# A change to a kernel

A Trainium2 kernel in raw Bass. Each change is traced through the code before it is run; then its result is given, and at the end why.

## The inputs

From the reference program:

~~~python
D_MODEL = 1024
BATCH = 1
SEQ = 256
DEPTH = 2
HEAD_DIM = 64
ATT_WIDTH = D_MODEL // 2
ATT_HEADS = ATT_WIDTH // HEAD_DIM
SG_WIDTH = D_MODEL // 4
SG_GROUPS = 4
SG_GROUP_DIM = SG_WIDTH // SG_GROUPS
CONV_WIDTH = D_MODEL // 4
MIX_WIDTH = ATT_WIDTH + SG_WIDTH + CONV_WIDTH
Q_OFF = 0
K_OFF = Q_OFF + ATT_WIDTH
V_OFF = K_OFF + ATT_WIDTH
SGU_OFF = V_OFF + ATT_WIDTH
SGV_OFF = SGU_OFF + SG_WIDTH
CA_OFF = SGV_OFF + SG_WIDTH
CG_OFF = CA_OFF + CONV_WIDTH
IN_COLS = CG_OFF + CONV_WIDTH
MOBA_BLOCK = 256
MOBA_TOPK = 3
Q_CHUNK = 128
SG_CHUNK = 128
CONV_TAPS = 31
ROPE_THETA = 10000.0
N_EXPERTS = 16
N_EXPERT_GROUPS = 4
EXPERTS_PER_GROUP = N_EXPERTS // N_EXPERT_GROUPS
TOP_K = 2
D_EXPERT = D_MODEL // 2
LN_EPS = 1e-5
NEG = -1e30
DEEPNORM_ALPHA = (2.0 * DEPTH) ** 0.25
DEEPNORM_BETA = (8.0 * DEPTH) ** -0.25
kernel_name = "hymba_moba_gmlp_conformer_grouped_moe"
_drawn_inputs = setup_inputs
def setup_inputs(seed: int = 0) -> dict:
    key = jax.random.key(seed)
    ks = jax.random.split(key, 24)
    f32 = jnp.float32
    nrm = lambda k, shape, sc: jax.random.normal(k, shape, f32) * sc
    gain = lambda k, shape: 1.0 + 0.02 * jax.random.normal(k, shape, f32)
    return {
        "x": jax.random.normal(ks[0], (BATCH, SEQ, D_MODEL), f32),
        "ln_in_g": gain(ks[1], (D_MODEL,)),
        "ln_in_b": nrm(ks[2], (D_MODEL,), 0.02),
        "w_in": nrm(ks[3], (DEPTH, D_MODEL, IN_COLS), D_MODEL ** -0.5),
        "w_out": nrm(ks[4], (DEPTH, MIX_WIDTH, D_MODEL), MIX_WIDTH ** -0.5 * DEEPNORM_BETA),
        "sg_ln_g": gain(ks[5], (DEPTH, SG_WIDTH)),
        "sg_ln_b": nrm(ks[6], (DEPTH, SG_WIDTH), 0.02),
        "sg_w": nrm(ks[7], (DEPTH, SG_GROUPS, SG_CHUNK, SG_CHUNK), SG_CHUNK ** -0.5),
        "sg_b": gain(ks[8], (DEPTH, SG_GROUPS, SG_CHUNK)),
        "conv_w": nrm(ks[9], (DEPTH, CONV_TAPS, CONV_WIDTH), CONV_TAPS ** -0.5),
        "conv_b": nrm(ks[10], (DEPTH, CONV_WIDTH), 0.02),
        "conv_ln_g": gain(ks[11], (DEPTH, CONV_WIDTH)),
        "conv_ln_b": nrm(ks[12], (DEPTH, CONV_WIDTH), 0.02),
        "ln_mix_g": gain(ks[13], (DEPTH, D_MODEL)),
        "ln_mix_b": nrm(ks[14], (DEPTH, D_MODEL), 0.02),
        "w_router": nrm(ks[15], (D_MODEL, N_EXPERTS), D_MODEL ** -0.5),
        "router_bias": nrm(ks[16], (N_EXPERTS,), 0.01),
        "w_gate": nrm(ks[17], (DEPTH, N_EXPERTS, D_MODEL, D_EXPERT), D_MODEL ** -0.5),
        "w_up": nrm(ks[18], (DEPTH, N_EXPERTS, D_MODEL, D_EXPERT), D_MODEL ** -0.5),
        "w_down": nrm(ks[19], (DEPTH, N_EXPERTS, D_EXPERT, D_MODEL), D_EXPERT ** -0.5 * DEEPNORM_BETA),
        "ln_ffn_g": gain(ks[20], (DEPTH, D_MODEL)),
        "ln_ffn_b": nrm(ks[21], (DEPTH, D_MODEL), 0.02),
    }
def setup_inputs(seed=0):
    import zlib
    import numpy as np
    out = dict(_drawn_inputs(seed))
    spreads = {}
    factors = {'sg_ln_g': 14.596,
     'sg_ln_b': 17.202,
     'sg_b': 4.627,
     'conv_b': 3.012,
     'conv_ln_g': 4.413,
     'conv_ln_b': 8.0}
    for name, (base, spread) in spreads.items():
        noise = np.random.default_rng([zlib.crc32(name.encode()), seed]).standard_normal(out[name].shape)
        drawn = base * np.exp(spread * noise) if base else spread * noise
        out[name] = __import__('jax').numpy.asarray(drawn.astype(out[name].dtype))
    for name, factor in factors.items():
        out[name] = (out[name] * factor).astype(out[name].dtype)
    return out
~~~

## The kernel

This version passes the check below. Parts that the changes do not touch are left out, as marked.

~~~python
import math
from contextlib import ExitStack
import numpy as np
import concourse.bass as bass
from concourse import mybir
ALU = mybir.AluOpType
ACT = mybir.ActivationFunctionType
AX_X = mybir.AxisListType.X
F32 = mybir.dt.float32
BF16 = mybir.dt.bfloat16
I32 = mybir.dt.int32
F32R = mybir.dt.float32r
P = 128
SEQ = 256
TB = SEQ // P
D = 1024
KC = D // P
DEPTH = 2
HD = 64
HEADS = 8
ATT = HEADS * HD
SG = 256
GROUPS = 4
CV = 256
CB = CV // P
TAPS = 31
PAD = TAPS - 1
EXPERTS = 16
EGROUPS = 4
PER_GROUP = EXPERTS // EGROUPS
DE = 512
FC = DE // P
PAIRS = EXPERTS // 2
SLOTS = 64
ROUNDS = SEQ // SLOTS
EPS = 1e-5
NEG = -1e30
ALPHA = (2.0 * DEPTH) ** 0.25
SCALE = HD ** -0.5
BANK = 512
UNIT = 4096
RING = 8
SLABS = 5 + 2
PAIR_UNITS = 6
LAYER_UNITS = SLABS + PAIR_UNITS * PAIRS
SLAB_COLS = [2048, 0, 512, 1536, 1024]
BODY = 4
TURNS = BODY * PAIR_UNITS // RING
ITERS = PAIRS // BODY
assert BODY * PAIR_UNITS % RING == 0
KEEP_START, KEEP_NORM, KEEP_MIX, KEEP_ROUTER, KEEP_SLOTS = 18, 17, 4, 12, 8
TR_ACT, TR_DVE = TB + 3, TB + 1
T_COS, T_SIN, T_IOTA, T_TIE, T_ID, T_BEFORE, T_MASK = 0, 64, 128, 192, 208, 336, 464
T_COLS = T_MASK + 256
SPLITS = 4
LN_TILES = 4 * TB
COL_NORMS = 2 * DEPTH
def constants():
    t = np.zeros((P, T_COLS), np.float32)
    half = HD // 2
# ... lines 61 to 72 left out
def trunk(nc, x, ln_in_g, ln_in_b, w_in, w_out, sg_ln_g, sg_ln_b, sg_w, sg_b, conv_w, conv_b,
          conv_ln_g, conv_ln_b, ln_mix_g, ln_mix_b, w_router, router_bias, w_gate, w_up, w_down,
          ln_ffn_g, ln_ffn_b, table, out):
    with ExitStack() as ctx:
        def sb(name, shape, dt=F32):
            return ctx.enter_context(nc.sbuf_tensor(name, [P] + shape, dt))
        def sem(name):
            return ctx.enter_context(nc.semaphore(name))
        bank = [ctx.enter_context(nc.psum_tensor(f"bank{i}", [P, BANK], F32)) for i in range(8)]
# ... lines 82 to 85 left out
        mix = sb("mix", [TB, D])
# ... lines 87 to 93 left out
        v_rows = mix[:, :, 0:ATT]
# ... lines 95 to 118 left out
        row_sum = sb("row_sum", [TB, HEADS])
        row_inv = sb("row_inv", [TB, HEADS])
# ... lines 121 to 127 left out
        prob0 = area_a[:, 0:1024].rearrange("p (h k) -> p h k", h=HEADS)
        prob1 = area_a[:, 1024:3072].rearrange("p (h k) -> p h k", h=HEADS)
# ... lines 130 to 133 left out
        probT = area_b[:, :].rearrange("p (g n) -> p g n", g=6)
        xe = area_a[:, 0:1024].rearrange("p (c s) -> p c s", c=KC)
        silu = area_a[:, 1024:1536]
        hid = area_a[:, 1536:2048]
        hidT = area_a[:, 2048:2560].rearrange("p (c s) -> p c s", c=FC)
        y = area_b[:, 0:1024]
        back = [area_b[:, 1024 + 256 * i:1280 + 256 * i].rearrange("p (b t) -> p b t", b=TB) for i in range(2)]
        pick = area_b[:, 1536:1792].rearrange("p (b s) -> p b s", b=TB)
# ... lines 142 to 145 left out
        orders = area_b[:, 0:3 * P]
# ... lines 147 to 151 left out
        w_split = [nc.alloc_sbuf_tensor_at(f"w_split{i}", [P, 2, BANK], F32R,
                                           offset=area_a_at + i * 4096 if i < 3 else area_b_at + 8192)
                   for i in range(SPLITS)]
        ident = tab[:, T_ID:T_ID + P]
# ... lines 156 to 166 left out
        used = sem("used")
# ... lines 168 to 177 left out
        tr_pe = sem("tr_pe")
# ... lines 179 to 189 left out
        conv_out = sem("conv_out")
# ... lines 191 to 199 left out
        max_ready = sem("max_ready")
        exp_done = sem("exp_done")
        probT_pe = sem("probT_pe")
        probT_ready = sem("probT_ready")
        pv_pe = sem("pv_pe")
        att_out = sem("att_out")
        proj_pe = sem("proj_pe")
        x_hi_ready = sem("x_hi_ready")
        x_lo_ready = sem("x_lo_ready")
# ... lines 209 to 218 left out
        class Pass:
            def __init__(self, name, used_sem, landed_sems, unit0, used0, pair0, rounds):
                self.unit0 = unit0
                self.load0 = unit0 if rounds == 1 and name == "main" else 0
                self.used0 = used0
                self.pair0 = pair0
                self.rounds = rounds
                self.used = used_sem
                self.landed = landed_sems
        def moe_sems(name):
            return {k: sem(f"{name}_{k}") for k in (
                "pick", "gathered", "pick_t", "xe", "back", "silu", "hid", "hid_t", "hidT", "y", "comb", "added", "renumber")}
        main_sems = moe_sems("moe")
        passes = []
        for l in range(DEPTH):
# ... lines 234 to 240 left out
        def unit_at(n):
            return ring[:, n % RING, :]
        def wait_unit(pe, n):
            pe.wait_ge(landed[n % RING], 16 * (n // RING + 1))
        def bcast_row(ap1d, n):
            return ap1d.rearrange("(a n) -> a n", a=1).to_broadcast([P, n])
        block = ctx.enter_context(nc.Block())
        @block.sync
        def _(sp):
# ... lines 250 to 257 left out
            def load_setup():
                sp.dma_start(ln_par[:, 0, :], bcast_row(ln_in_g, D)).then_inc(par_in, 16)
                sp.dma_start(ln_par[:, 1, :], bcast_row(ln_in_b, D)).then_inc(par_in, 16)
                sp.dma_start(taps_rows[0:DEPTH * TAPS, :], conv_w.rearrange("l k c -> (l k) c")).then_inc(setup_in, 16)
                sp.dma_start(taps_rows[DEPTH * TAPS:, :], conv_b).then_inc(setup_in, 16)
                sp.dma_start(sgb_rows, sg_b.rearrange("l g t -> (l g) t")).then_inc(setup_in, 16)
                sp.dma_start(sgw_rows, sg_w.rearrange("l g t s -> t (l g) s")).then_inc(setup_in, 16)
            def load_small():
                sp.dma_start(orders, table[:, T_BEFORE:T_COLS]).then_inc(small_in, 16)
                sp.dma_start(w_rt[:, :, :], w_router.rearrange("(p c) n -> p c n", c=KC)).then_inc(small_in, 16)
                sp.dma_start(r_bias[:, :], bcast_row(router_bias, EXPERTS)).then_inc(small_in, 16)
                for dst, g, s in ((sg_ln, sg_ln_g, sg_ln_b), (cv_ln, conv_ln_g, conv_ln_b)):
                    for i, src in enumerate((g, s)):
                        sp.dma_start(dst[:, :, i, :],
                                     src.rearrange("(a l) n -> a l n", a=1).to_broadcast([P, DEPTH, SG]))\
                          .then_inc(small_in, 16)
            def load_slab(l, i, n):
                if n >= RING:
                    sp.wait_ge(used, n - RING + 1)
                dst = unit_at(n).rearrange("p (c n) -> p c n", c=KC)
                if i < 5:
                    src = w_in[l].rearrange("(p c) n -> p c n", c=KC)[:, :, SLAB_COLS[i]:SLAB_COLS[i] + BANK]
                else:
                    src = w_out[l].rearrange("(p c) n -> p c n", c=KC)[:, :, (i - 5) * BANK:(i - 4) * BANK]
                if n == 0:
                    sp.dma_start(dst[:, :, CV:], src[:, :, CV:]).then_inc(first_half_in, 16)
                    sp.dma_start(dst[:, :, 0:CV], src[:, :, 0:CV]).then_inc(landed[0], 16)
                else:
                    sp.dma_start(dst, src).then_inc(landed[n % RING], 16)
            def load_pairs(l, ps, rnd, it):
                for j in range(BODY):
                    first = it * (2 * BODY) + 2 * j
                    for u in range(PAIR_UNITS):
                        k = PAIR_UNITS * j + u
                        turn = rnd * (ITERS * BODY * PAIR_UNITS) + it * (BODY * PAIR_UNITS)
                        sp.wait_ge(ps.used, turn + (ps.used0 + k - RING + 1))
                        half = u // 2 if u < 4 else u - 4
                        if u < 4:
# ... lines 296 to 326 left out
        def _(pe):
# ... lines 328 to 340 left out
            def keep_clock(at, n):
                for _ in range(n):
                    pe.matmul(bank[at][:, :], ones_bf[:, :], ones_bf[:, :].unsqueeze(1).to_broadcast([P, 4, P]),
                              start=True, stop=True)
            def turn(src, b):
                for half in range(2):
                    dst = bank[2 * b + half]
                    for c in range(4):
                        mm = pe.transpose(dst[:, c * P:(c + 1) * P], src[:, b, 4 * half + c::KC], ident)
                    mm.then_inc(tr_pe, 1)
            def wait_xT(l, stage, b):
                pe.wait_ge(tr_act, TR_ACT * l + (b + 1 if stage == 0 else TB + 2 + b))
                pe.wait_ge(tr_dve, TR_DVE * l + (b + 1 if stage == 0 else TB + b))
            def block_slab(n, b, dst):
                wait_unit(pe, n)
                w = unit_at(n).rearrange("p (c n) -> p c n", c=KC)
                for c in range(KC):
                    mm = pe.matmul(dst[:, :], xT[:, c, b * P:(b + 1) * P], w[:, c, :],
                                   start=c == 0, stop=c == KC - 1)
                if b == TB - 1:
                    mm.then_inc(used, 1)
                return mm
            def product(l, i, b):
                n, c = i // KC, i % KC
                if c % 4 == 0:
                    pe.wait_ge(x_lo_ready, 2 * TB * l + TB * (c // 4) + b + 1)
                pe.wait_ge(w_lo_ready, 2 * KC * l + i + 1)
                w = w_split[i % SPLITS]
                for k, (x, part) in enumerate(((x_hi, 0), (x_hi, 1), (x_lo, 0))):
                    mm = pe.matmul(bank[4 + 2 * b + n][:, :], x[:, c, b * P:(b + 1) * P], w[:, part, :],
                                   start=c == 0 and k == 0, stop=c == KC - 1 and k == 2)
                    if c == KC - 1 and b == 0 and k == 0:
                        mm.then_inc(used, 1)
                if b == TB - 1:
                    mm.then_inc(chunk_used, 1)
                return mm
            def rows_slab(n, banks):
                for b in range(TB):
                    block_slab(n, b, bank[banks[b]])
            def experts(l, ps, rnd, it):
                s = ps.s
                pairs_before = rnd * PAIRS + it * BODY
                def nth(name, j, k=1, per=1):
                    pe.wait_ge(s[name], pairs_before * per + ((ps.pair0 + j) * per + k))
                def landed_unit(k):
                    at = (ps.unit0 + k) % RING
                    turns = rnd * (ITERS * TURNS * 16) + it * (TURNS * 16)
                    pe.wait_ge(ps.landed[at], turns + 16 * ((ps.load0 + k) // RING + 1))
                    return ring[:, at, :]
# ... lines 390 to 405 left out
                def gate_up(j):
                    for u in range(4):
                        if u % 2 == 0:
                            nth("xe", j, u // 2 + 1, 2)
                        w = landed_unit(PAIR_UNITS * j + u).rearrange("p (e c n) -> p e c n", e=2, c=4)
                        for c in range(4):
                            for e in range(2):
                                k = 4 * (u // 2) + c
                                mm = pe.matmul(bank[2 + u % 2][e * SLOTS:(e + 1) * SLOTS, :],
                                               xe[:, k, e * SLOTS:(e + 1) * SLOTS], w[:, e, c, :],
                                               start=k == 0, stop=k == KC - 1)
                        mm.then_inc(ps.used, 1)
                def turn_hid(j):
                    nth("hid", j)
                    for c in range(FC):
                        mm = pe.transpose(bank[2][:, c * P:(c + 1) * P], hid[:, c::FC], ident)
                    mm.then_inc(s["hid_t"], 1)
                def down(j):
                    nth("hidT", j)
                    for u in range(2):
# ... lines 426 to 431 left out
                                                   hidT[:, k, e * SLOTS:(e + 1) * SLOTS],
                                                   w[:, e, c, n * BANK:(n + 1) * BANK],
                                                   start=k == 0, stop=k == FC - 1)
                        mm.then_inc(ps.used, 1)
                def combine(j):
                    nth("y", j, 2, 2)
                    nth("back", min(j + 1, BODY - 1))
                    for k in range(4):
                        b, n = k // 2, k % 2
                        if k == 1 and j:
                            nth("added", j - 1, 4, 4)
                        if k >= 2:
                            nth("added", j, k - 1, 4)
                        mm = pe.matmul(bank[(7, 4)[k % 2]][:, :], back[j % 2][:, b, :],
                                       y[:, n * BANK:(n + 1) * BANK], start=True, stop=True)
                        mm.then_inc(s["comb"], 1)
                gather(0)
                for j in range(BODY):
# ... lines 450 to 463 left out
            for l in range(DEPTH):
# ... lines 465 to 528 left out
                                       start=False, stop=True, skip_group_check=True)
                        if hp % 2 == 1:
                            mm.then_inc(scores_pe, 1)
                block_slab(u0 + 4, 1, bank[5])
                pe.wait_ge(v_ready, TB * l + 1)
                for b in range(TB):
                    pe.wait_ge(sgv_ready, TB * l + b + 1)
                    for g in range(GROUPS):
                        mm = pe.matmul(bank[4][:, b * SG + g * HD:b * SG + (g + 1) * HD], sgwT[:, l, g, :],
                                       uv[:, b, SG + g * HD:SG + (g + 1) * HD], start=True, stop=True)
                mm.then_inc(spatial_pe, 1)
                pe.wait_ge(exp_done, 2 * HEADS * l + HEADS)
                for g in range(2):
                    for i in range(4):
                        mm = pe.transpose(bank[6 + g][:, i * P:(i + 1) * P], prob0[:, 4 * g + i, :], ident)
                    mm.then_inc(probT_pe, 1)
                for g in range(4):
                    pe.wait_ge(exp_done, 2 * HEADS * l + HEADS + 4 * (g // 2 + 1))
                    for i in range(4):
                        mm = pe.transpose(bank[g][:, i * P:(i + 1) * P],
                                          prob1[:, 2 * g + i // 2, (i % 2) * P:(i % 2 + 1) * P], ident)
                    mm.then_inc(probT_pe, 1)
                pe.wait_ge(sg_out, l + 1)
                pe.wait_ge(v_ready, TB * (l + 1))
                for hd in range(HEADS):
                    if hd % 4 == 0:
                        pe.wait_ge(probT_ready, 6 * l + hd // 4 + 1)
                    mm = pe.matmul(bank[4][:, hd * HD:(hd + 1) * HD], probT[:, hd // 4, (hd % 4) * P:(hd % 4 + 1) * P],
                                   v_rows[:, 0, hd * HD:(hd + 1) * HD], start=True, stop=True)
                mm.then_inc(pv_pe, 1)
                for hd in range(HEADS):
                    if hd % 2 == 0:
                        pe.wait_ge(probT_ready, 6 * l + 2 + hd // 2 + 1)
                    for kb in range(TB):
                        i = 2 * (hd % 2) + kb
                        mm = pe.matmul(bank[5][:, hd * HD:(hd + 1) * HD], probT[:, 2 + hd // 2, i * P:(i + 1) * P],
                                       v_rows[:, kb, hd * HD:(hd + 1) * HD], start=kb == 0, stop=kb == 1)
                mm.then_inc(pv_pe, 1)
                pe.wait_ge(conv_out, l + 1)
                for b in range(TB):
                    pe.wait_ge(att_out, TB * l + b + 1)
                    turn(mix, b)
                for c in range(2 * KC - SPLITS):
                    for b in range(TB):
                        product(l, c, b)
# ... lines 574 to 612 left out
        def _(act):
            def next_params(gain, shift, free_after):
                act.wait_ge(h_ready, free_after)
                act.dma_start(ln_par[:, 0, :], bcast_row(gain, D)).then_inc(par_in, 16)
                act.dma_start(ln_par[:, 1, :], bcast_row(shift, D)).then_inc(par_in, 16)
            def scaled_columns(stage, norm, parts):
                for b, half in parts:
                    act.wait_ge(tr_pe, 4 * stage + 2 * b + half + 1)
                    for i in range(4):
                        c = 4 * half + i
                        ins = act.activation(xT[:, c, b * P:(b + 1) * P], bank[2 * b + half][:, i * P:(i + 1) * P],
                                             ACT.Identity, scale=col_par[:, norm, 0, c:c + 1],
                                             bias=col_par[:, norm, 1, c:c + 1])
                    ins.then_inc(tr_act, 1)
            def w_high(l, i):
                n = l * LAYER_UNITS + 5 + i // KC
                if i % KC == 0:
                    act.wait_ge(landed[n % RING], 16 * (n // RING + 1))
                if i >= SPLITS:
                    act.wait_ge(chunk_used, 2 * KC * l + i - SPLITS + 1)
                c = i % KC
                act.activation(w_split[i % SPLITS][:, 0, :], unit_at(n)[:, c * BANK:(c + 1) * BANK], ACT.Copy)\
                   .then_inc(w_hi_ready, 1)
            def x_high(l):
                for half in range(2):
                    for b in range(TB):
                        act.wait_ge(tr_pe, 4 * (3 * l + 1) + 2 * b + half + 1)
                        act.activation(x_hi[:, 4 * half:4 * half + 4, b * P:(b + 1) * P],
                                       bank[2 * b + half][:, :].rearrange("p (c t) -> p c t", c=4), ACT.Copy)\
                           .then_inc(x_hi_ready, 1)
            def experts(l, ps, rnd, it):
                s = ps.s
                pairs_before = rnd * PAIRS + it * BODY
                units_before = pairs_before * PAIR_UNITS
                def nth(name, j, k=1, per=1):
                    act.wait_ge(s[name], pairs_before * per + ((ps.pair0 + j) * per + k))
                def tokens(j):
                    for half in range(2):
                        nth("gathered", j, half + 1, 2)
                        act.activation(xe[:, 4 * half:4 * half + 4, :],
                                       bank[half][:, :].rearrange("p (c s) -> p c s", c=4), ACT.Copy)\
                           .then_inc(s["xe"], 1)
                    nth("pick_t", j)
                    act.activation(back[j % 2], bank[7][:, 0:SEQ].rearrange("p (b t) -> p b t", b=TB), ACT.Copy)\
                       .then_inc(s["back"], 1)
                tokens(0)
                for j in range(BODY):
                    act.wait_ge(ps.used, units_before + (ps.used0 + PAIR_UNITS * j + 4))
                    act.activation(silu, bank[2][:, :], ACT.Silu).then_inc(s["silu"], 1)
                    if j < BODY - 1:
                        tokens(j + 1)
                    act.wait_ge(ps.used, units_before + (ps.used0 + PAIR_UNITS * (j + 1)))
                    for n in range(2):
                        act.activation(y[:, n * BANK:(n + 1) * BANK], bank[5 + n][:, :], ACT.Copy)\
                           .then_inc(s["y"], 1)
            act.preload_act_table(ACT.Identity)
            act.wait_ge(col_par_in, 16 * 6)
            for l in range(DEPTH):
                scaled_columns(3 * l, 2 * l, [(0, 0), (1, 0)])
                act.wait_ge(used, l * LAYER_UNITS + 1)
                act.activation(conv_sig, bank[5][:, :].rearrange("p (c t) -> p c t", c=CB), ACT.Sigmoid)\
                   .then_inc(sig_ready, 1)
                next_params(ln_mix_g[l], ln_mix_b[l], 2 * TB * l + TB)
                act.wait_ge(conv_ln_done, TB * (l + 1))
                act.activation(mix[:, :, ATT + SG:D], mix[:, :, ATT + SG:D], ACT.Silu).then_inc(conv_out, 1)
                act.wait_ge(used, l * LAYER_UNITS + 4)
                for b in range(TB):
                    act.activation(uv[:, b, :], bank[6 + b][:, :], ACT.Gelu_apprx_tanh).then_inc(gelu_ready, 1)
# ... lines 681 to 686 left out
                for qb in range(TB):
                    act.wait_ge(max_ready, TB * l + qb + 1)
                    for hd in range(HEADS):
                        if qb == 0:
# ... lines 691 to 694 left out
                        act.activation(dst, src, ACT.Exp, bias=neg_max[:, qb, hd:hd + 1], scale=SCALE,
                                       accum_out=row_sum[:, qb, hd:hd + 1]).then_inc(exp_done, 1)
                act.wait_ge(used, l * LAYER_UNITS + 5)
                act.activation(v_rows[:, 1, :], bank[5][:, :], ACT.Copy).then_inc(v_ready, 1)
                act.wait_ge(probT_pe, 6 * (l + 1))
                for i in range(SPLITS - 1):
                    w_high(l, i)
                x_high(l)
                act.wait_ge(pv_pe, TB * (l + 1))
                for i in range(SPLITS - 1, 2 * KC):
                    w_high(l, i)
                scaled_columns(3 * l + 2, 2 * l + 1, [(0, 0), (0, 1), (1, 0)])
# ... lines 707 to 722 left out
            def inverse_deviations(n):
                for _ in range(n):
                    i = norms[0]
                    norms[0] += 1
                    pool.wait_ge(ln_var, i + 1)
                    pool.tensor_tensor(rstd[:, i:i + 1], var_eps[:, i:i + 1], half_neg[:, :], ALU.pow)\
                        .then_inc(ln_rstd, 1)
# ... lines 730 to 738 left out
            def gain_and_shift(b, first):
                pool.wait_ge(norm_ready, first + b + 1)
                pool.wait_ge(par_in, 32 * (first // TB + 1))
                pool.tensor_tensor(h[:, b, :], normal[:, b, :], ln_par[:, 0, :], ALU.mult).then_inc(gain_step, 1)
                products[0] += 1
                pool.wait_ge(gain_step, products[0])
                pool.tensor_tensor(h[:, b, :], h[:, b, :], ln_par[:, 1, :], ALU.add).then_inc(h_ready, 1)
            def rotate(l, i):
                for b in range(TB):
                    pool.wait_ge(rot_products, 2 * TB * l + 2 * i + b + 1)
                    a = by_cos[b].rearrange("p (h x d) -> p h x d", h=HEADS, x=2)
                    s = by_sin[b].rearrange("p (h x d) -> p h x d", h=HEADS, x=2)
                    o = qk_rows[:, b, i * ATT:(i + 1) * ATT].rearrange("p (h x d) -> p h x d", h=HEADS, x=2)
                    pool.tensor_tensor(o[:, :, 0, :], a[:, :, 0, :], s[:, :, 1, :], ALU.subtract)
                    pool.tensor_tensor(o[:, :, 1, :], a[:, :, 1, :], s[:, :, 0, :], ALU.add).then_inc(rot_done, 1)
# ... lines 754 to 769 left out
        def _(dve):
            steps = [0]
            def step(ins):
                steps[0] += 1
                ins.then_inc(dve_step, 1)
                dve.wait_ge(dve_step, steps[0])
            norms = [0]
            def norm_stats(src, b, width):
                parts = max(1, width // BANK)
                w = width // parts
                for k in range(parts):
                    ins = dve.bn_stats(stats[:, b, k, :], src[:, k * w:(k + 1) * w])
                step(ins)
                return norm_variance(b, parts)
            def norm_variance(b, parts):
                i = norms[0]
                norms[0] += 1
                step(dve.bn_aggr(mv[:, b, :], stats[:, b, 0:parts, :]))
                dve.tensor_scalar(var_eps[:, i:i + 1], mv[:, b, 1:2], EPS, None, ALU.add).then_inc(ln_var, 1)
                return i
            def norm_apply(i, src, dst, b, gain, shift, signal):
                step(dve.scalar_tensor_tensor(out=dst, in0=src, scalar=mv[:, b, 0:1], in1=gain,
                                              op0=ALU.subtract, op1=ALU.mult))
                dve.wait_ge(ln_rstd, i + 1)
                dve.scalar_tensor_tensor(out=dst, in0=dst, scalar=rstd[:, i:i + 1], in1=shift,
                                         op0=ALU.mult, op1=ALU.add).then_inc(signal, 1)
            def norm_center(i, src, b):
                dve.wait_ge(ln_rstd, i + 1)
                dve.tensor_scalar(normal[:, b, :], src, mv[:, b, 0:1], rstd[:, i:i + 1], ALU.subtract, ALU.mult)\
                   .then_inc(norm_ready, 1)
            def layer_norms(src, dst, gain, shift, width, signal):
                i = [norm_stats(src(b), b, width) for b in range(TB)]
                for b in range(TB):
                    norm_apply(i[b], src(b), dst(b), b, gain, shift, signal)
            def scaled_columns(stage, norm, blocks=range(TB)):
                for b in blocks:
                    dve.wait_ge(tr_pe, 4 * stage + 2 * b + 2)
                    for c in range(4):
                        ins = dve.tensor_scalar(xT[:, 4 + c, b * P:(b + 1) * P], bank[2 * b + 1][:, c * P:(c + 1) * P],
                                                col_par[:, norm, 0, 4 + c:5 + c], col_par[:, norm, 1, 4 + c:5 + c],
                                                ALU.mult, ALU.add)
                    ins.then_inc(tr_dve, 1)
            def w_low(l, i):
                dve.wait_ge(w_hi_ready, 2 * KC * l + i + 1)
                w, c = w_split[i % SPLITS], i % KC
                dve.tensor_tensor(w[:, 1, :], unit_at(l * LAYER_UNITS + 5 + i // KC)[:, c * BANK:(c + 1) * BANK],
                                  w[:, 0, :].bitcast(F32), ALU.subtract).then_inc(w_lo_ready, 1)
            def x_low(l):
                for half in range(2):
                    for b in range(TB):
                        dve.wait_ge(x_hi_ready, 2 * TB * l + TB * half + b + 1)
                        dve.tensor_tensor(x_lo[:, 4 * half:4 * half + 4, b * P:(b + 1) * P],
                                          bank[2 * b + half][:, :].rearrange("p (c t) -> p c t", c=4),
                                          x_hi[:, 4 * half:4 * half + 4, b * P:(b + 1) * P].bitcast(F32), ALU.subtract)\
                           .then_inc(x_lo_ready, 1)
            def residual(l, b, n):
                half = h[:, b, n * BANK:(n + 1) * BANK]
                step(dve.scalar_tensor_tensor(out=half, in0=half, scalar=ALPHA, in1=bank[4 + 2 * b + n][:, :],
                                              op0=ALU.mult, op1=ALU.add))
                return dve.bn_stats(stats[:, b, n, :], half)
            def rotary_products(l, i):
                for b in range(TB):
                    src = bank[2 * i + b][:, :].rearrange("p (h d) -> p h d", d=HD // 2)
                    if i == 1:
                        dve.wait_ge(rot_done, 2 * TB * l + b + 1)
                    for t0, dst in ((T_COS, by_cos[b]), (T_SIN, by_sin[b])):
                        angle = tab[:, t0 + b * 32:t0 + (b + 1) * 32].unsqueeze(1).to_broadcast([P, 16, 32])
                        ins = dve.tensor_tensor(dst.rearrange("p (h d) -> p h d", d=HD // 2), src, angle, ALU.mult)
                    ins.then_inc(rot_products, 1)
# ... lines 839 to 849 left out
                def ranks(v, n, m, dst):
                    them = v.rearrange("p (g j) -> p g j", j=m).unsqueeze(2).to_broadcast([P, n, m, m])
                    one = v.rearrange("p (g j) -> p g j", j=m).unsqueeze(3).to_broadcast([P, n, m, m])
                    c0 = cmp[:, 0, 0:n * m * m].rearrange("p (g i j) -> p g i j", i=m, j=m)
                    c1 = cmp[:, 1, 0:n * m * m].rearrange("p (g i j) -> p g i j", i=m, j=m)
                    dve.tensor_tensor(c0, them, one, ALU.is_gt)
                    step(dve.tensor_tensor(c1, them, one, ALU.is_equal))
                    step(dve.tensor_tensor(c1, c1, tie.unsqueeze(1).to_broadcast([P, n, m, m]), ALU.mult))
                    step(dve.tensor_tensor(c0, c0, c1, ALU.add))
                    step(dve.tensor_reduce(dst, c0, AX_X, ALU.add))
# ... lines 860 to 883 left out
            def experts(l, ps, rnd, it):
                s = ps.s
                pairs_before = rnd * PAIRS + it * BODY
                units_before = pairs_before * PAIR_UNITS
                def nth(name, j, k=1, per=1):
                    dve.wait_ge(s[name], pairs_before * per + ((ps.pair0 + j) * per + k))
                def picks(j):
                    if j:
                        nth("pick_t", j - 1)
                    elif ps.rounds > 1:
                        dve.wait_ge(s["renumber"], rnd + 1)
                    pair = it * BODY + j
                    nums = slot[:, bass.ds(pair, 1), :, :].rearrange("p i b e -> p (i b e)")
                    wts = gate[:, bass.ds(pair, 1), :, :].rearrange("p i b e -> p (i b e)")
                    p3 = pick.rearrange("p b (e s) -> p (b e) s", e=2)
                    w3 = pick_w.rearrange("p b (e s) -> p (b e) s", e=2)
                    dve.tensor_tensor(p3, iota.unsqueeze(1).to_broadcast([P, 4, SLOTS]),
                                      nums.unsqueeze(2).to_broadcast([P, 4, SLOTS]), ALU.is_equal)\
                       .then_inc(s["pick"], 1)
                    nth("pick", j, 1, 2)
                    dve.tensor_tensor(w3, p3, wts.unsqueeze(2).to_broadcast([P, 4, SLOTS]), ALU.mult)\
                       .then_inc(s["pick"], 1)
                def add_back(j):
                    for k in range(4):
                        b, n = k // 2, k % 2
                        nth("comb", j, k + 1, 4)
                        a = acc[:, b, n * BANK:(n + 1) * BANK]
                        dve.tensor_tensor(a, a, bank[(7, 4)[k % 2]][:, :], ALU.add).then_inc(s["added"], 1)
                picks(0)
                for j in range(BODY):
                    if j < BODY - 1:
                        picks(j + 1)
                    nth("silu", j)
                    dve.tensor_tensor(hid, silu, bank[3][:, :], ALU.mult).then_inc(s["hid"], 1)
                    if j:
                        add_back(j - 1)
                    nth("hid_t", j)
                    dve.tensor_copy(hidT, bank[2][:, :].rearrange("p (c s) -> p c s", c=FC)).then_inc(s["hidT"], 1)
                add_back(BODY - 1)
                nth("added", BODY - 1, 4, 4)
# ... lines 924 to 930 left out
            for l in range(DEPTH):
# ... lines 932 to 980 left out
                for qb in range(TB):
                    for i in range((2, 4)[qb]):
                        dve.wait_ge(scores_pe, 6 * l + 2 * qb + i + 1)
                        if qb == 0:
                            src = bank[6 + i][:, :].rearrange("p (h k) -> p h k", h=4)
# ... lines 986 to 989 left out
                        ins = dve.tensor_reduce(dst, src, AX_X, ALU.max)
                    step(ins)
                    dve.tensor_scalar(neg_max[:, qb, :], row_max[:, qb, :], -SCALE, None, ALU.mult).then_inc(max_ready, 1)
                dve.wait_ge(spatial_pe, l + 1)
                for b in range(TB):
                    for g in range(GROUPS):
                        ins = dve.scalar_tensor_tensor(
                            out=mix[:, b, ATT + g * HD:ATT + (g + 1) * HD],
                            in0=bank[4][:, b * SG + g * HD:b * SG + (g + 1) * HD],
                            scalar=sgbT[:, l * GROUPS + g:l * GROUPS + g + 1],
                            in1=uv[:, b, g * HD:(g + 1) * HD], op0=ALU.add, op1=ALU.mult)
                ins.then_inc(sg_out, 1)
                for g in range(6):
                    dve.wait_ge(probT_pe, 6 * l + g + 1)
                    dve.tensor_copy(probT[:, g, :], bank[(g + 6) if g < 2 else g - 2][:, :]).then_inc(probT_ready, 1)
                step(dve.reciprocal(row_inv[:, :, :], row_sum[:, :, :]))
                for i in range(SPLITS - 1):
                    w_low(l, i)
                dve.wait_ge(pv_pe, TB * (l + 1))
                for qb in range(TB):
                    dve.tensor_tensor(mix[:, qb, 0:ATT].rearrange("p (h d) -> p h d", h=HEADS),
                                      bank[4 + qb][:, :].rearrange("p (h d) -> p h d", h=HEADS),
                                      row_inv[:, qb, :].unsqueeze(2).to_broadcast([P, HEADS, HD]), ALU.mult)\
                       .then_inc(att_out, 1)
                x_low(l)
                for i in range(SPLITS - 1, 2 * KC):
                    w_low(l, i)
# ... lines 1017 to 1047 left out
_ORDER = ["x", "ln_in_g", "ln_in_b", "w_in", "w_out", "sg_ln_g", "sg_ln_b", "sg_w", "sg_b", "conv_w", "conv_b",
          "conv_ln_g", "conv_ln_b", "ln_mix_g", "ln_mix_b", "w_router", "router_bias", "w_gate", "w_up", "w_down",
          "ln_ffn_g", "ln_ffn_b"]
def kernel(**inputs):
# ... lines 1052 to 1055 left out
    for name in _ORDER:
        a = np.ascontiguousarray(inputs[name])
        arrays[f"in_{name}"] = a
        args.append(nc.dram_tensor(f"in_{name}", a.shape, mybir.dt.from_np(a.dtype), kind="ExternalInput").ap())
    arrays["in_table"] = constants()
    args.append(nc.dram_tensor("in_table", (P, T_COLS), F32, kind="ExternalInput").ap())
    args.append(nc.dram_tensor("out_0", (1, SEQ, D), F32, kind="ExternalOutput").ap())
# ... lines 1063 to 1066 left out
~~~

## The check

Each version is built for the chip and then run in the instruction-level simulator with its race detector on. The run must end, and the outputs must be finite and agree with the reference within bounds. A version can fail by a data race, a semaphore race, a deadlock, NaN or inf, wrong values, a read of memory that it has not written, or a refusal by the build. The simulator fills memory that was never written with NaN and refuses most reads of bytes that still belong to an earlier tile. The race detector takes semaphore waits and drains, with what follows from them, as order. Queue order serves between TensorE's matmuls and transposes, except in the row-tile case below; on another engine it does not order a compute instruction's write after an earlier compute instruction's read, whatever the distance. It also counts as data races, when nothing orders them, two engines on one PSUM bank and 32-partition quadrant, reads included; two matmuls from different row tiles of one tiling mode into one bank and quadrant; and two Pool instructions in which different Q7 cores both read or both write the same 16 partitions, the cores being counted from each operand's start partition. A wait on an engine's compute instruction covers its earlier compute instructions. Most reads of SBUF or PSUM bytes last written under another tensor's name are refused, padding included.

## Change 1, to the kernel above

~~~diff
--- before.py
+++ after.py
@@ -52,6 +52,7 @@
 TR_ACT, TR_DVE = TB + 3, TB + 1
 T_COS, T_SIN, T_IOTA, T_TIE, T_ID, T_BEFORE, T_MASK = 0, 64, 128, 192, 208, 336, 464
 T_COLS = T_MASK + 256
+OUT_CHUNKS = [4, 5, 6, 7, 0, 1, 2, 3]
 SPLITS = 4
 LN_TILES = 4 * TB
 COL_NORMS = 2 * DEPTH
@@ -200,9 +201,9 @@
         max_ready = sem("max_ready")
         exp_done = sem("exp_done")
         probT_pe = sem("probT_pe")
-        probT_ready = sem("probT_ready")
-        pv_pe = sem("pv_pe")
-        att_out = sem("att_out")
+        prob_ready = sem("prob_ready")
+        probT_act = sem("probT_act")
+        probT_dve = sem("probT_dve")
         proj_pe = sem("proj_pe")
         x_hi_ready = sem("x_hi_ready")
         x_lo_ready = sem("x_lo_ready")
@@ -227,7 +228,7 @@
                 self.landed = landed_sems
         def moe_sems(name):
             return {k: sem(f"{name}_{k}") for k in (
-                "pick", "gathered", "pick_t", "xe", "back", "silu", "hid", "hid_t", "hidT", "y", "comb", "added", "renumber")}
+                "pick", "gathered", "pick_t", "xe", "back", "silu", "hid", "hid_t", "hidT", "down_half", "y", "comb", "added", "renumber")}
         main_sems = moe_sems("moe")
         passes = []
         for l in range(DEPTH):
@@ -278,7 +279,7 @@
                 if i < 5:
                     src = w_in[l].rearrange("(p c) n -> p c n", c=KC)[:, :, SLAB_COLS[i]:SLAB_COLS[i] + BANK]
                 else:
-                    src = w_out[l].rearrange("(p c) n -> p c n", c=KC)[:, :, (i - 5) * BANK:(i - 4) * BANK]
+                    src = w_out[l].rearrange("(c p) n -> p c n", p=P)[:, :, (i - 5) * BANK:(i - 4) * BANK]
                 if n == 0:
                     sp.dma_start(dst[:, :, CV:], src[:, :, CV:]).then_inc(first_half_in, 16)
                     sp.dma_start(dst[:, :, 0:CV], src[:, :, 0:CV]).then_inc(landed[0], 16)
@@ -361,15 +362,15 @@
                     mm.then_inc(used, 1)
                 return mm
             def product(l, i, b):
-                n, c = i // KC, i % KC
-                if c % 4 == 0:
-                    pe.wait_ge(x_lo_ready, 2 * TB * l + TB * (c // 4) + b + 1)
+                n, k0 = i // KC, i % KC
+                if k0 % 4 == 0:
+                    pe.wait_ge(x_lo_ready, 2 * TB * l + TB * (k0 // 4) + b + 1)
                 pe.wait_ge(w_lo_ready, 2 * KC * l + i + 1)
                 w = w_split[i % SPLITS]
                 for k, (x, part) in enumerate(((x_hi, 0), (x_hi, 1), (x_lo, 0))):
-                    mm = pe.matmul(bank[4 + 2 * b + n][:, :], x[:, c, b * P:(b + 1) * P], w[:, part, :],
-                                   start=c == 0 and k == 0, stop=c == KC - 1 and k == 2)
-                    if c == KC - 1 and b == 0 and k == 0:
+                    mm = pe.matmul(bank[4 + 2 * b + n][:, :], x[:, k0, b * P:(b + 1) * P], w[:, part, :],
+                                   start=k0 == 0 and k == 0, stop=k0 == KC - 1 and k == 2)
+                    if k0 == KC - 1 and b == 0 and k == 0:
                         mm.then_inc(used, 1)
                 if b == TB - 1:
                     mm.then_inc(chunk_used, 1)
@@ -432,12 +433,15 @@
                                                    hidT[:, k, e * SLOTS:(e + 1) * SLOTS],
                                                    w[:, e, c, n * BANK:(n + 1) * BANK],
                                                    start=k == 0, stop=k == FC - 1)
+                            if u == 1 and n == 0:
+                                mm.then_inc(s["down_half"], 1)
                         mm.then_inc(ps.used, 1)
                 def combine(j):
-                    nth("y", j, 2, 2)
                     nth("back", min(j + 1, BODY - 1))
                     for k in range(4):
-                        b, n = k // 2, k % 2
+                        n, b = k // 2, k % 2
+                        if b == 0:
+                            nth("y", j, n + 1, 2)
                         if k == 1 and j:
                             nth("added", j - 1, 4, 4)
                         if k >= 2:
@@ -529,7 +533,6 @@
                                        start=False, stop=True, skip_group_check=True)
                         if hp % 2 == 1:
                             mm.then_inc(scores_pe, 1)
-                block_slab(u0 + 4, 1, bank[5])
                 pe.wait_ge(v_ready, TB * l + 1)
                 for b in range(TB):
                     pe.wait_ge(sgv_ready, TB * l + b + 1)
@@ -537,37 +540,38 @@
                         mm = pe.matmul(bank[4][:, b * SG + g * HD:b * SG + (g + 1) * HD], sgwT[:, l, g, :],
                                        uv[:, b, SG + g * HD:SG + (g + 1) * HD], start=True, stop=True)
                 mm.then_inc(spatial_pe, 1)
-                pe.wait_ge(exp_done, 2 * HEADS * l + HEADS)
-                for g in range(2):
+                block_slab(u0 + 4, 1, bank[5])
+                for g in range(6):
+                    pe.wait_ge(prob_ready, 3 * l + g // 2 + 1)
                     for i in range(4):
-                        mm = pe.transpose(bank[6 + g][:, i * P:(i + 1) * P], prob0[:, 4 * g + i, :], ident)
-                    mm.then_inc(probT_pe, 1)
-                for g in range(4):
-                    pe.wait_ge(exp_done, 2 * HEADS * l + HEADS + 4 * (g // 2 + 1))
-                    for i in range(4):
-                        mm = pe.transpose(bank[g][:, i * P:(i + 1) * P],
-                                          prob1[:, 2 * g + i // 2, (i % 2) * P:(i % 2 + 1) * P], ident)
+                        src = prob0[:, 4 * g + i, :] if g < 2 else prob1[:, 2 * g - 4 + i // 2, (i % 2) * P:(i % 2 + 1) * P]
+                        mm = pe.transpose(bank[(g + 6) % 8][:, i * P:(i + 1) * P], src, ident)
                     mm.then_inc(probT_pe, 1)
                 pe.wait_ge(sg_out, l + 1)
+                pe.wait_ge(conv_out, l + 1)
                 pe.wait_ge(v_ready, TB * (l + 1))
+                for b in range(TB):
+                    if b == 1:
+                        pe.wait_ge(probT_act, 3 * l + 1)
+                    for i in range(4):
+                        mm = pe.transpose(bank[5 + 2 * b][:, i * P:(i + 1) * P], mix[:, b, ATT + i * P:ATT + (i + 1) * P], ident)
+                    mm.then_inc(tr_pe, 1)
+                pe.wait_ge(probT_dve, 3 * l + 2)
                 for hd in range(HEADS):
-                    if hd % 4 == 0:
-                        pe.wait_ge(probT_ready, 6 * l + hd // 4 + 1)
-                    mm = pe.matmul(bank[4][:, hd * HD:(hd + 1) * HD], probT[:, hd // 4, (hd % 4) * P:(hd % 4 + 1) * P],
-                                   v_rows[:, 0, hd * HD:(hd + 1) * HD], start=True, stop=True)
-                mm.then_inc(pv_pe, 1)
-                for hd in range(HEADS):
-                    if hd % 2 == 0:
-                        pe.wait_ge(probT_ready, 6 * l + 2 + hd // 2 + 1)
+                    hp, e = hd // 2, hd % 2
+                    mm = pe.matmul(bank[0][e * HD:(e + 1) * HD, hp * P:(hp + 1) * P], v_rows[:, 0, hd * HD:(hd + 1) * HD],
+                                   probT[:, hd // 4, (hd % 4) * P:(hd % 4 + 1) * P], start=True, stop=True)
+                mm.then_inc(tr_pe, 1)
+                for hp in range(HEADS // 2):
+                    pe.wait_ge((probT_dve, probT_act)[hp % 2], 3 * l + 2 + hp // 2)
                     for kb in range(TB):
-                        i = 2 * (hd % 2) + kb
-                        mm = pe.matmul(bank[5][:, hd * HD:(hd + 1) * HD], probT[:, 2 + hd // 2, i * P:(i + 1) * P],
-                                       v_rows[:, kb, hd * HD:(hd + 1) * HD], start=kb == 0, stop=kb == 1)
-                mm.then_inc(pv_pe, 1)
-                pe.wait_ge(conv_out, l + 1)
-                for b in range(TB):
-                    pe.wait_ge(att_out, TB * l + b + 1)
-                    turn(mix, b)
+                        for e in range(2):
+                            hd = 2 * hp + e
+                            i = 2 * e + kb
+                            mm = pe.matmul(bank[1][e * HD:(e + 1) * HD, hp * P:(hp + 1) * P],
+                                           v_rows[:, kb, hd * HD:(hd + 1) * HD], probT[:, 2 + hp, i * P:(i + 1) * P],
+                                           start=kb == 0, stop=kb == 1)
+                mm.then_inc(tr_pe, 1)
                 for c in range(2 * KC - SPLITS):
                     for b in range(TB):
                         product(l, c, b)
@@ -630,15 +634,15 @@
                     act.wait_ge(landed[n % RING], 16 * (n // RING + 1))
                 if i >= SPLITS:
                     act.wait_ge(chunk_used, 2 * KC * l + i - SPLITS + 1)
-                c = i % KC
+                c = OUT_CHUNKS[i % KC]
                 act.activation(w_split[i % SPLITS][:, 0, :], unit_at(n)[:, c * BANK:(c + 1) * BANK], ACT.Copy)\
                    .then_inc(w_hi_ready, 1)
             def x_high(l):
                 for half in range(2):
                     for b in range(TB):
-                        act.wait_ge(tr_pe, 4 * (3 * l + 1) + 2 * b + half + 1)
+                        act.wait_ge(tr_pe, 4 * (3 * l + 1) + TB * half + b + 1)
                         act.activation(x_hi[:, 4 * half:4 * half + 4, b * P:(b + 1) * P],
-                                       bank[2 * b + half][:, :].rearrange("p (c t) -> p c t", c=4), ACT.Copy)\
+                                       bank[(5 + 2 * b, b)[half]][:, :].rearrange("p (c t) -> p c t", c=4), ACT.Copy)\
                            .then_inc(x_hi_ready, 1)
             def experts(l, ps, rnd, it):
                 s = ps.s
@@ -661,8 +665,11 @@
                     act.activation(silu, bank[2][:, :], ACT.Silu).then_inc(s["silu"], 1)
                     if j < BODY - 1:
                         tokens(j + 1)
-                    act.wait_ge(ps.used, units_before + (ps.used0 + PAIR_UNITS * (j + 1)))
                     for n in range(2):
+                        if n == 0:
+                            nth("down_half", j)
+                        else:
+                            act.wait_ge(ps.used, units_before + (ps.used0 + PAIR_UNITS * (j + 1)))
                         act.activation(y[:, n * BANK:(n + 1) * BANK], bank[5 + n][:, :], ACT.Copy)\
                            .then_inc(s["y"], 1)
             act.preload_act_table(ACT.Identity)
@@ -696,11 +703,14 @@
                                        accum_out=row_sum[:, qb, hd:hd + 1]).then_inc(exp_done, 1)
                 act.wait_ge(used, l * LAYER_UNITS + 5)
                 act.activation(v_rows[:, 1, :], bank[5][:, :], ACT.Copy).then_inc(v_ready, 1)
+                for g in (1, 3, 5):
+                    act.wait_ge(probT_pe, 6 * l + g + 1)
+                    act.activation(probT[:, g, :], bank[(g + 6) % 8][:, :], ACT.Copy).then_inc(probT_act, 1)
                 act.wait_ge(probT_pe, 6 * (l + 1))
                 for i in range(SPLITS - 1):
                     w_high(l, i)
                 x_high(l)
-                act.wait_ge(pv_pe, TB * (l + 1))
+                act.wait_ge(tr_pe, 4 * (3 * l + 2))
                 for i in range(SPLITS - 1, 2 * KC):
                     w_high(l, i)
                 scaled_columns(3 * l + 2, 2 * l + 1, [(0, 0), (0, 1), (1, 0)])
@@ -811,17 +821,24 @@
                     ins.then_inc(tr_dve, 1)
             def w_low(l, i):
                 dve.wait_ge(w_hi_ready, 2 * KC * l + i + 1)
-                w, c = w_split[i % SPLITS], i % KC
+                w, c = w_split[i % SPLITS], OUT_CHUNKS[i % KC]
                 dve.tensor_tensor(w[:, 1, :], unit_at(l * LAYER_UNITS + 5 + i // KC)[:, c * BANK:(c + 1) * BANK],
                                   w[:, 0, :].bitcast(F32), ALU.subtract).then_inc(w_lo_ready, 1)
             def x_low(l):
+                dve.wait_ge(tr_pe, 4 * (3 * l + 1) + 3)
                 for half in range(2):
                     for b in range(TB):
                         dve.wait_ge(x_hi_ready, 2 * TB * l + TB * half + b + 1)
                         dve.tensor_tensor(x_lo[:, 4 * half:4 * half + 4, b * P:(b + 1) * P],
-                                          bank[2 * b + half][:, :].rearrange("p (c t) -> p c t", c=4),
+                                          bank[(5 + 2 * b, b)[half]][:, :].rearrange("p (c t) -> p c t", c=4),
                                           x_hi[:, 4 * half:4 * half + 4, b * P:(b + 1) * P].bitcast(F32), ALU.subtract)\
                            .then_inc(x_lo_ready, 1)
+            def over_sums(l, qb, h0, h1):
+                dve.wait_ge(exp_done, 2 * HEADS * l + HEADS * qb + h1)
+                step(dve.reciprocal(row_inv[:, qb, h0:h1], row_sum[:, qb, h0:h1]))
+                e = (prob0, prob1)[qb][:, h0:h1, :]
+                dve.tensor_tensor(e, e, row_inv[:, qb, h0:h1].unsqueeze(2).to_broadcast([P, h1 - h0, (qb + 1) * P]),
+                                  ALU.mult).then_inc(prob_ready, 1)
             def residual(l, b, n):
                 half = h[:, b, n * BANK:(n + 1) * BANK]
                 step(dve.scalar_tensor_tensor(out=half, in0=half, scalar=ALPHA, in1=bank[4 + 2 * b + n][:, :],
@@ -905,7 +922,7 @@
                        .then_inc(s["pick"], 1)
                 def add_back(j):
                     for k in range(4):
-                        b, n = k // 2, k % 2
+                        n, b = k // 2, k % 2
                         nth("comb", j, k + 1, 4)
                         a = acc[:, b, n * BANK:(n + 1) * BANK]
                         dve.tensor_tensor(a, a, bank[(7, 4)[k % 2]][:, :], ALU.add).then_inc(s["added"], 1)
@@ -990,6 +1007,7 @@
                         ins = dve.tensor_reduce(dst, src, AX_X, ALU.max)
                     step(ins)
                     dve.tensor_scalar(neg_max[:, qb, :], row_max[:, qb, :], -SCALE, None, ALU.mult).then_inc(max_ready, 1)
+                over_sums(l, 0, 0, HEADS)
                 dve.wait_ge(spatial_pe, l + 1)
                 for b in range(TB):
                     for g in range(GROUPS):
@@ -999,18 +1017,13 @@
                             scalar=sgbT[:, l * GROUPS + g:l * GROUPS + g + 1],
                             in1=uv[:, b, g * HD:(g + 1) * HD], op0=ALU.add, op1=ALU.mult)
                 ins.then_inc(sg_out, 1)
-                for g in range(6):
+                over_sums(l, 1, 0, HEADS // 2)
+                over_sums(l, 1, HEADS // 2, HEADS)
+                for g in (0, 2, 4):
                     dve.wait_ge(probT_pe, 6 * l + g + 1)
-                    dve.tensor_copy(probT[:, g, :], bank[(g + 6) if g < 2 else g - 2][:, :]).then_inc(probT_ready, 1)
-                step(dve.reciprocal(row_inv[:, :, :], row_sum[:, :, :]))
+                    dve.tensor_copy(probT[:, g, :], bank[(g + 6) % 8][:, :]).then_inc(probT_dve, 1)
                 for i in range(SPLITS - 1):
                     w_low(l, i)
-                dve.wait_ge(pv_pe, TB * (l + 1))
-                for qb in range(TB):
-                    dve.tensor_tensor(mix[:, qb, 0:ATT].rearrange("p (h d) -> p h d", h=HEADS),
-                                      bank[4 + qb][:, :].rearrange("p (h d) -> p h d", h=HEADS),
-                                      row_inv[:, qb, :].unsqueeze(2).to_broadcast([P, HEADS, HD]), ALU.mult)\
-                       .then_inc(att_out, 1)
                 x_low(l)
                 for i in range(SPLITS - 1, 2 * KC):
                     w_low(l, i)
~~~

### Trace

1. Hunks in order.
- `OUT_CHUNKS` is a new chunk order.
- `probT_ready`, `pv_pe`, `att_out` go; `prob_ready`, `probT_act`, `probT_dve` come; `down_half` is added to `moe_sems`.
- `load_slab` reads `w_out` as `(c p)`.
- `product` only renames its index.
- `down` adds an increment; `combine` loops n outside b and waits on `y` by halves.
- PE attention: slab 4 block 1 moves after the spatial matmuls; six transposes use bank `(g + 6) % 8`; mix transposes go to banks 5 and 7; attention outputs go transposed to banks 0 and 1.
- ACT: chunk order, `x_high` banks, split `y` copies, `probT` copies for g = 1, 3, 5.
- DVE: `w_low` chunk order, `x_low` banks, `over_sums`, `add_back` order, `probT` copies for g = 0, 2, 4; the `mix` scaling goes.

2. Does the new layout give the right sum? With `(c p)`, slab chunk c holds rows 128c + p. k0 = 0 uses chunk 4, rows 512..639, and `x_hi[:, 0]` comes from the transpose of `mix[:, b, ATT + 0*P...]`, columns 512..639. k0 = 4 uses chunk 0, rows 0..127; bank b, columns `hp*P` with hp = 0, holds head 0 on partitions 0..63 and head 1 on 64..127, which are columns 0..127. k0 = 7 takes chunk 3 and hp = 3. `w_high` and `w_low` use the same list, so the values match.

3. Are the probabilities normalised before transposing? `over_sums(l, 0, 0, 8)` waits `exp_done` at 16l + 8, steps the reciprocal, multiplies `prob0` and increments `prob_ready` to 3l + 1. The two qb = 1 calls wait 16l + 12 and 16l + 16. PE waits 3l + 1 for g = 0, 1; 3l + 2 for g = 2, 3 (heads 0..3); 3l + 3 for g = 4, 5 (heads 4..7). The heads agree. The old `exp_done` waits that freed score banks 6, 7, then 0, 1, then 2, 3 are implied by these. `row_inv` slices are disjoint within a layer, and later steps order the next layer's writes.

4. Can the moved slab block deadlock? ACT waits `used` at 5 only after all sixteen exponentials, which need `max_ready` alone. The spatial matmuls wait `v_ready` at TB*l + 1 and `sgv_ready`, neither of which needs block 1 in bank 5. DVE waits `spatial_pe` after `over_sums(l, 0, ...)`, which needs only exponentials. No cycle shows; who raises `sgv_ready` lies in left-out lines.

5. Mix transposes, b = 0: bank 5 was last read by ACT's `v_rows[:, 1, :]` copy, and `pe.wait_ge(v_ready, TB * (l + 1))` closes that. b = 1: bank 7 held g = 1, copied by ACT as its first `probT_act`; `pe.wait_ge(probT_act, 3 * l + 1)` precedes the write. `sg_out` and `conv_out` cover the `mix` columns read.

6. Attention for query block 0 writes bank 0. Bank 0 held g = 2, since (2 + 6) % 8 = 0, read by DVE's second copy. `pe.wait_ge(probT_dve, 3 * l + 2)` closes it. Its operands, `probT` g = 0 (DVE's first) and g = 1 (ACT's first), are both ready.

7. Attention for query block 1 writes bank 1. Who last reads bank 1? g = 3 gives (3 + 6) % 8 = 1, and ACT copies it with `act.activation(probT[:, g, :], bank[(g + 6) % 8][:, :], ACT.Copy)`, bringing `probT_act` to 3l + 2. On PE, `pe.wait_ge((probT_dve, probT_act)[hp % 2], 3 * l + 2 + hp // 2)` runs as follows: hp = 0 waits `probT_dve` at 3l + 2; hp = 1 waits `probT_act` at 3l + 2; hp = 2 waits `probT_dve` at 3l + 3; hp = 3 waits `probT_act` at 3l + 3. Each wait matches the operand `probT[:, 2 + hp]`. The destination is bank 1 from hp = 0 on, however, and by then PE knows only `probT_act` >= 3l + 1, the copy of g = 1.

8. Does anything else order ACT's g = 3 copy before the hp = 0 write? `v_ready` at TB*(l+1) and `conv_out` come from ACT instructions before the copies. `probT_dve` at 3l + 2 comes from DVE's copy of g = 2, which waits `probT_pe` at 6l + 3 and, earlier, `exp_done` and `spatial_pe`; none is raised by ACT's g = 3 copy or anything after it. `prob_ready` and `sg_out` are earlier still. ACT's copy waits `probT_pe` at 6l + 4, which puts it after the transpose only. So ACT reads bank 1, all 128 partitions, while PE may write columns 0..127 of bank 1 with `start=True`. The bytes are the same and the bank and quadrants are the same. The Trainium skill's page on PSUM says two engines on one bank and quadrant collide, reads included, and that the hardware does not arbitrate. This is an unordered pair in layer 0 already.

9. Accumulation in bank 1: each hp opens e = 0 on partitions 0..63 and e = 1 on 64..127, then adds kb = 1 to both. The zero regions are separate quadrants, as the Trainium skill's PSUM page gives them, so neither start clears the other. K is 128 in all of them, so there are no different row tiles.

10. Downstream: `x_high` waits +1, +2, +3, +4 for banks 5, 7, 0, 1, which is PE's increment order; four `tr_pe` increments per stage remain. Products write banks 4 and 6 first, freed by `sg_out` and DVE's g = 0 copy; banks 5 and 7 are written at n = 1, after `x_lo_ready`. `w_split[3]` covers g = 4, 5 of `probT` and is written after `tr_pe` reaches 4(3l + 2).

11. Experts: ACT reads bank 5 after `down_half` while PE fills bank 6. `combine` waits `y` 1 at k = 0 and `y` 2 at k = 2; `add_back` uses the same (n, b) order. Part of `down` is left out; nothing printed fails here.

12. Weighing: arithmetic, counts and progress hold. The certain fault is step 7: the hp = 0 matmul into bank 1 is not ordered after ACT's g = 3 copy out of that bank. The missing order does not depend on timing, so the race detector should report it in layer 0. The forecast is a data race on PSUM bank 1.

Verdict before the run: it fails with a data race (chance of passing: 4 in 100).

### Result

The version failed with a data race.

~~~text
PsumBankConflict: PSUM bank conflict (core 0): PE WRITE(bank1) and the earlier Activation READ(bank1) both use PSUM bank 1, partitions 0-31, and nothing orders them: the earlier instruction is Activation instruction #36 and engine PE is only synchronized with Activation instructions through #35.
Prior Instruction I-3628 : ACT Activation wait:S[probT_pe]>=4 out=[dt.float32@area_b_set+1536:[[3072, 128], [1, 512]]] in=[dt.float32@bank1_set:[[512, 128], [1, 512]], 0, 1, 0] func=ActivationFunctionType.Copy  update:S[probT_act]++1
Current Instruction I-1032 :  PE Matmult wait:S[probT_dve]>=2 out=[dt.float32@bank1_set:[[512, 64], [1, 128]]] in=[dt.float32@area_b_set+1024:[[3072, 128], [1, 128]], dt.float32@mix_set:[[2048, 128], [1, 64]]] start_tensor_calc=True stop_tensor_calc=False tile_size=(128, 64) tile_position=(0, 0) 
~~~

## Trying a fix

Step 7 found it: PE I-1032 is the hp = 0 write to `bank1`, waiting only `probT_dve` >= 2; Activation I-3628 (#36) is the g = 3 copy, raising `probT_act` to 2, beyond #35. The whole bank needs that count before hp = 0. Likely the same kind of slip: `x_low` waits `tr_pe` at +3, yet `probT` is read until +4; `x_lo` likely overlays it.

~~~diff
--- before.py
+++ after.py
@@ -563,4 +563,5 @@
                                    probT[:, hd // 4, (hd % 4) * P:(hd % 4 + 1) * P], start=True, stop=True)
                 mm.then_inc(tr_pe, 1)
+                pe.wait_ge(probT_act, 3 * l + 2)
                 for hp in range(HEADS // 2):
                     pe.wait_ge((probT_dve, probT_act)[hp % 2], 3 * l + 2 + hp // 2)
@@ -826,5 +827,5 @@
                                   w[:, 0, :].bitcast(F32), ALU.subtract).then_inc(w_lo_ready, 1)
             def x_low(l):
-                dve.wait_ge(tr_pe, 4 * (3 * l + 1) + 3)
+                dve.wait_ge(tr_pe, 4 * (3 * l + 1) + 4)
                 for half in range(2):
                     for b in range(TB):
~~~

The new PE wait puts ACT's g = 3 copy before every write to bank 1. That copy needs only the fourth transpose group, already issued, so no cycle arises. The DVE wait at +4 puts `x_low` after all attention reads; PE reaches that count from copies DVE has already made. No semaphore count changes. The remaining risk is storage shared through left-out lines, chiefly where `x_hi` lies, since `x_high` now starts at +1. Chance of passing: 83 in 100.

The patched version passed the check.

The run confirms that the patched version passes the check (not run on a chip); the wait on PE cures the race. "PE reaches that count from copies DVE has already made" is false: ACT's copies for g = 1, 3 and 5 are needed too. The `x_low` wait has no part in the reported conflict. The `x_lo` overlay was guessed, since the lines that place `x_lo` are left out, and its hunk was not tested alone; it keeps the first three of `x_low`'s four subtractions from overlapping query block 1's attention.

## Why change 1 failed

The rule is the check's: two engines on one PSUM bank and quadrant need an order between them, reads included. Before the change, query block 1's outputs went to bank 5, which held no transposed probabilities and was released by the `v_ready` wait. A chip can be harmed too: `PSUM_COLLISION` and wrong data where the read and the write overlap, or transposed probabilities overwritten before they are copied.

The trace in hindsight. The forecast of the trace was right. Steps 7 and 8 decided it: they separated the operand waits from the destination's release, worked the hp waits by hand, and showed that nothing else orders the g = 3 copy.

Step 3's pairing of the score banks with heads of query block 1, and step 11's order inside `down`, rest partly on left-out lines. The failing run stopped at this conflict; the patched version keeps the code those two steps treat, and its pass settles them in the simulator.

The runs named no second fault. The trace did not weigh the `tr_pe` wait in `x_low`, which the patched version tightens; where `x_lo` lies is in left-out lines, so the printed text does not show whether the failing version had a fault there too.

To carry over. For each matmul, check that the waits up to it cover the earlier accesses by other engines, reads included, to the PSUM bank and quadrants that it writes, as well as the writers of its operands. Where evacuation is split between two engines with separate semaphores, a wait for an operand need not cover the destination.
